# A change to a kernel

A Trainium2 kernel in raw Bass. Each change is traced through the code before it is run; then its result is given, and at the end why.

## The inputs

From the reference program:

~~~python
D_MODEL = 1024
BATCH = 1
SEQ = 1024
DEPTH = 1
HEAD_DIM = 64
BLOCK = 128
NEG_INF = -1e30
A_HEADS = 8
A_KV_HEADS = 2
A_WINDOW = 128
B_HEADS = 8
B_PATTERNS = ((128, 1), (512, 4), (2048, 16))
C_HEADS = 8
IDX_HEADS = 4
IDX_DIM = 64
TOPK_MAX = 256
D_HEADS = 8
N_BRANCH = 4
BRANCH_WIDTH = 8 * HEAD_DIM
N_ALIBI_HEADS = A_HEADS + B_HEADS + C_HEADS
D_FF = 2816
CONV_WIDTH = 3
LN_EPS = 1e-5
DEEPNORM_ALPHA = (2 * DEPTH) ** 0.25
DEEPNORM_BETA = (8 * DEPTH) ** -0.25
IN_SPLIT_SIZES = (
    A_HEADS * HEAD_DIM, A_KV_HEADS * HEAD_DIM, A_KV_HEADS * HEAD_DIM,
    B_HEADS * HEAD_DIM, B_HEADS * HEAD_DIM, B_HEADS * HEAD_DIM,
    C_HEADS * HEAD_DIM, HEAD_DIM, HEAD_DIM, IDX_HEADS * IDX_DIM, IDX_DIM, IDX_HEADS,
    D_HEADS * HEAD_DIM, D_HEADS * HEAD_DIM, D_HEADS * HEAD_DIM, D_HEADS,
)
IN_WIDTH = sum(IN_SPLIT_SIZES)
kernel_name = "hybrid_gated_parallel_mixer_deepnorm"
_drawn_inputs = setup_inputs
def setup_inputs(seed: int = 0) -> dict:
    key = jax.random.key(seed)
    ks = jax.random.split(key, 17)
    nrm = lambda k, shape, scale: jax.random.normal(k, shape, jnp.float32) * scale
    return {
        "x": nrm(ks[0], (BATCH, SEQ, D_MODEL), 1.0),
        "w_in": nrm(ks[1], (DEPTH, D_MODEL, IN_WIDTH), D_MODEL ** -0.5),
        "b_forget": jnp.linspace(1.0, 6.0, D_HEADS, dtype=jnp.float32)[None] + nrm(ks[2], (DEPTH, D_HEADS), 0.1),
        "sinks": nrm(ks[3], (DEPTH, A_HEADS), 0.5),
        "w_branch": nrm(ks[4], (DEPTH, N_BRANCH, BRANCH_WIDTH, D_MODEL), BRANCH_WIDTH ** -0.5),
        "w_gate": nrm(ks[5], (DEPTH, D_MODEL, N_BRANCH * D_MODEL), D_MODEL ** -0.5),
        "b_gate": nrm(ks[6], (DEPTH, N_BRANCH * D_MODEL), 0.1),
        "w_out": nrm(ks[7], (DEPTH, D_MODEL, D_MODEL), DEEPNORM_BETA * D_MODEL ** -0.5),
        "ln1_g": 1.0 + nrm(ks[8], (DEPTH, D_MODEL), 0.02),
        "ln1_b": nrm(ks[9], (DEPTH, D_MODEL), 0.02),
        "w_up": nrm(ks[10], (DEPTH, D_MODEL, D_FF), D_MODEL ** -0.5),
        "w_ffn_gate": nrm(ks[11], (DEPTH, D_MODEL, D_FF), D_MODEL ** -0.5),
        "conv_w": nrm(ks[12], (DEPTH, CONV_WIDTH, D_FF), CONV_WIDTH ** -0.5),
        "conv_b": nrm(ks[13], (DEPTH, D_FF), 0.02),
        "w_down": nrm(ks[14], (DEPTH, D_FF, D_MODEL), DEEPNORM_BETA * D_FF ** -0.5),
        "ln2_g": 1.0 + nrm(ks[15], (DEPTH, D_MODEL), 0.02),
        "ln2_b": nrm(ks[16], (DEPTH, D_MODEL), 0.02),
    }
def setup_inputs(seed=0):
    import zlib
    import numpy as np
    out = dict(_drawn_inputs(seed))
    spreads = {}
    factors = {'sinks': 6.62,
     'b_gate': 7.101,
     'ln1_g': 2.854,
     'ln1_b': 2.708,
     'conv_b': 8.0,
     'ln2_g': 2.863,
     'ln2_b': 2.858}
    for name, (base, spread) in spreads.items():
        noise = np.random.default_rng([zlib.crc32(name.encode()), seed]).standard_normal(out[name].shape)
        drawn = base * np.exp(spread * noise) if base else spread * noise
        out[name] = jnp.asarray(drawn.astype(out[name].dtype))
    for name, factor in factors.items():
        out[name] = (out[name] * factor).astype(out[name].dtype)
    return out
~~~

## The kernel

This version passes the check below. Parts that the changes do not touch are left out, as marked.

~~~python
import math
from contextlib import ExitStack
import numpy as np
import concourse.bass as bass
from concourse import mybir
F32 = mybir.dt.float32
F32R = mybir.dt.float32r
BF16 = mybir.dt.bfloat16
U32 = mybir.dt.uint32
U8 = mybir.dt.uint8
ALU = mybir.AluOpType
ACT = mybir.ActivationFunctionType
P = 128
D_MODEL = 1024
SEQ = 1024
NTOK = SEQ // P
NKT = D_MODEL // P
HALF = 512
HD = 64
# ... lines 20 to 23 left out
D_FF = 2816
NFF = D_FF // P
NCONV = 3
H_SLOTS = 8
LN_EPS = 1e-5
ALPHA = 2.0 ** 0.25
HUGE = 1e30
A, B, C, D = range(4)
# ... lines 32 to 44 left out
FIRST_TOPK = TOPK // P
SC_OFF = {}
# ... lines 47 to 51 left out
PT_SLOTS = 3
PROB_SLOTS = 3
# ... lines 54 to 66 left out
    def next(self, k=1):
        self.n += k
        return self.n
# ... lines 70 to 92 left out
BANK_OF = [sorted(set(_banks), key=_banks.index).index(g) for g in _banks]
# ... lines 94 to 145 left out
    at = {A: ((3, "q0", 0), (5, "q0", 1), (6, "q1", None)),
          C: ((8, "q0", 0), (14, "q0", 1), (16, "q1", None))}.get(
        br, ((3, "k0", 0), (6, "k0", 1), (10, "q0", 0), (14, "q", 1), (15, "q1", 0), (16, "k1", 0), (17, "k1", 1),
             (18, "v", 0), (21, "v", 1)))
# ... lines 150 to 174 left out
PRODUCTS = ([(0, 1), (1, 1), (0, 2), (1, 2)] + [(n, p) for n in range(2) for p in (6, 5, 7, 3, 4)]
            + [(n, p) for n in range(2, NFF) for p in (1, 6, 2, 5, 7, 3, 4)])
AT = {np_: q for q, np_ in enumerate(PRODUCTS)}
OP_SLOTS = 8
OP_EARLY = 4
OP_AHEAD = 6
# ... lines 181 to 190 stand in the diff
def pieces(n, size=HALF):
    return [(s, min(size, n - s)) for s in range(0, n, size)]
def build_layer(nc, x, w_in, b_forget, sinks, w_branch, w_gate, b_gate, w_out, ln1_g, ln1_b,
                w_up, w_ffn_gate, conv_w, conv_b, w_down, ln2_g, ln2_b, out):
    STEPS = steps()
    ctx = ExitStack()
    def sem(name):
        return ctx.enter_context(nc.semaphore(name))
    def sb(name, shape, dt=F32, scope=ctx):
        return scope.enter_context(nc.sbuf_tensor(name, shape, dt))
    with ctx:
        act_at = -(-nc.sbuf_base // 32) * 32
        act_hi = sb("act_hi", [P, NKT, SEQ], F32R)
        act_lo = sb("act_lo", [P, NKT, SEQ], F32R)
        w_raw = sb("w_raw", [P, 2, 1024])
        mid = sb("mid", [P, NKT, SEQ])
# ... lines 207 to 239 left out
        KB = 1024
        raw_at, wo_at = act_at + 64 * KB, mixer_at
        t23 = nc.alloc_sbuf_tensor_at("t23", [P, 4, 2, 2, HALF], F32R, offset=raw_at)
        gelu_s = nc.alloc_sbuf_tensor_at("gelu_s", [P, 2, SEQ], F32, offset=raw_at + 32 * KB)
        t4 = nc.alloc_sbuf_tensor_at("t4", [P, 2, 4, HALF], F32R, offset=raw_at + 40 * KB)
# ... lines 245 to 251 stand in the diff
        w_sum = nc.alloc_sbuf_tensor_at("w_sum", [P, 4, HALF], F32, offset=wo_at + 24 * KB)
        up_s = nc.alloc_sbuf_tensor_at("up_s", [P, SEQ], F32, offset=wo_at + 32 * KB)
# ... lines 254 to 269 stand in the diff
        chunk = [chunk2[:, 0:HALF], chunk2[:, HALF:1024]]
        obank = [obank2[:, 0:HALF], obank2[:, HALF:1024]]
        c_dram = nc.dram_tensor("c_forget", [HEADS, SEQ], F32, kind="Internal").ap()
# ... lines 273 to 278 stand in the diff
        late_params = sem("late_params")
# ... lines 280 to 289 left out
        turned_free = sem("turned_free")
# ... lines 291 to 294 left out
        t_lo = sem("t_lo")
# ... lines 296 to 299 left out
        op_lo = sem("op_lo")
        product_done = sem("product_done")
        first_taken = sem("first_taken")
        second_taken = sem("second_taken")
        combined = sem("combined")
        conv_set = sem("conv_set")
        conv_done = sem("conv_done")
        gelu_done = sem("gelu_done")
# ... lines 308 to 314 stand in the diff
        down_full = [sem(f"down_full{t}") for t in range(4)]
        down_free = [sem(f"down_free{t}") for t in range(4)]
# ... lines 317 to 340 left out
        split_done = sem("split_done")
# ... lines 342 to 345 left out
        ln_loaded = sem("ln_loaded")
        out_ready = sem("out_ready")
# ... lines 348 to 357 left out
        def stage(br):
            return mid[:, 3, :] if br in (B, D) else staged
        o_hi, o_lo = heads[:, 0:4, :], heads[:, 4:8, :]
# ... lines 361 to 367 stand in the diff
            if br == A:
# ... lines 369 to 384 left out
        def half_cols(h):
            return slice(h * HALF, (h + 1) * HALF)
# ... lines 387 to 395 left out
        def w_tile(src, c0, cols, kt=NKT):
# ... lines 397 to 464 left out
        def operand_source(n, p):
            if p in (1, 2):
                return up_raw[:, n % 2, (p - 1) * HALF:p * HALF]
            return gate_raw[:, n % 2, HALF:SEQ] if p == 4 else w_sum[:, SUM_OF[p], :]
        def product_place(n, p):
# ... lines 470 to 488 stand in the diff
            tiles, halves, splits, probs = (Tally(), Tally()), Tally(), Tally(), Tally()
# ... lines 490 to 694 left out
            for at, step in enumerate(STEPS):
# ... lines 696 to 819 left out
                elif kind == "up":
                    for q, (n, p) in enumerate(PRODUCTS):
# ... lines 822 to 845 left out
                        hi, lo = operand(q, 0), operand(q, 1)
                        for k in range(4):
                            cols = tokens_of(k)
                            for m, (w, part) in enumerate(((hi, 0), (hi, 1), (lo, 0))):
                                moving = tokens(p, part, k)
                                dst = place.rearrange("p (j t) -> p j t", t=P) if p in (6, 7) else place
                                last = nc.tensor.matmul(dst, w[:, cols], moving,
                                                        start=(p in (1, 6, 5) and k == 0 and m == 0),
                                                        stop=(k == 3 and m == 2),
# ... lines 855 to 889 stand in the diff
            ring = Tally()
            def load_weights(source):
                dram, kt, cols, _k = source
                g = ring.next() - 1
                if g >= 2:
                    sp.wait_ge(lo_ready, g - 1)
                at = 0
# ... lines 897 to 901 left out
            def load_up(n):
                sp.dma_start(up_raw[:, n % 2, :].rearrange("p (k c) -> p k c", c=P), w_tile(w_up[0], n * P, P)
                             ).then_inc(up_loaded[n % 2], 16)
            def load_gate(n):
# ... lines 906 to 915 stand in the diff
            def store_h(n):
# ... lines 917 to 928 stand in the diff
                sp.dma_start(mid[:, t, :], x[0, t * P:(t + 1) * P, :]).then_inc(x_loaded[t], 16)
            def forget_bias(h):
                if h == 0:
                    sp.wait_ge(c_stored, 16)
                sp.wait_ge(bias_used, h + 1)
                sp.dma_start((bias, dist)[h % 2][:, :], c_dram[h].partition_broadcast(P)
                             ).then_inc(c_bias[h % 2], 16)
            for step in STEPS[3:]:
# ... lines 937 to 957 left out
                if step[0] == "outproj":
                    for row, t in enumerate(ROWS):
                        sp.wait_ge(split_done, O_SPLITS + row + 1)
                        sp.dma_start(mid[:, row, :], x[0, t * P:(t + 1) * P, :]).then_inc(x_loaded[t], 16)
                    for n in range(2):
                        load_up(n)
                    for row, t in enumerate(ROWS):
                        if row == NTOK - 1:
                            sp.wait_ge(*outproj_done[0])
                            for n in range(2):
                                load_gate(n)
# ... lines 969 to 1005 stand in the diff
                sp.wait_ge(out_ready, NTOK + s)
                sp.dma_start(out[0, (NTOK - 1) * P:, half_cols(s)], mid[:, NTOK - 1, half_cols(s)]
                             ).then_inc(out_stored, 16)
            sp.wait_ge(out_stored, 16 * (NTOK + 1))
        @block.scalar
        def _(act):
# ... lines 1012 to 1041 left out
            def part(dst, src, func=ACT.Copy, **kw):
                nc.scalar.activation(dst, src, func, **kw).then_inc(act_part, 1)
# ... lines 1044 to 1057 left out
            def take_first(n):
                act.wait_ge(product_done, AT[n, 1] + 1)
                if n >= 2:
                    act.wait_ge(combined, 5 * (n - 2) + COMBINED[4])
                nc.scalar.activation(first_s[:, n % 2, :], product_place(n, 1), ACT.Copy).then_inc(first_taken, 1)
            def gelu(n):
                act.wait_ge(conv_done, n + 1)
                if n >= 2:
                    act.wait_ge(h_stored[n % 2], 16 * (n // 2))
                elif n == 0:
                    act.wait_ge(t_lo, 16)
                    act.wait_ge(x1_stored[NTOK - 2], 16)
# ... lines 1070 to 1089 stand in the diff
                last = nc.scalar.activation(prob_slot(br, u)[:, 0:n], prob_slot(br, u)[:, 0:n], ACT.Exp,
                                            bias=att_stat(0, u), scale=-1.0, accum_out=att_stat(1, u))
                if u % 2 == 1:
                    if br == A:
                        last = nc.scalar.activation(att_pair(2, u // 2), att_pair(0, u // 2), ACT.Exp,
                                                    bias=sink[:, h:h + 1])
                    last.then_inc(exp_done, 1)
# ... lines 1097 to 1179 left out
            for step in STEPS:
# ... lines 1181 to 1296 left out
                elif kind == "outproj":
# ... lines 1298 to 1303 left out
                    def x1_hi(row):
# ... lines 1305 to 1314 left out
                        else:
                            if j == 0:
                                act.wait_ge(lo_ready, len(ring_list))
                            else:
                                act.wait_ge(t_lo, 4 * j)
# ... lines 1320 to 1325 left out
                    for row in range(NTOK):
                        tiles[(row + 1) % 2].next()
                        if row >= 1:
# ... lines 1329 to 1335 stand in the diff
                    operands(AT[0, 5])
                    x1_hi(NTOK - 1)
                elif kind == "up":
                    for q in range(2, len(PRODUCTS)):
# ... lines 1340 to 1350 left out
                        elif p == 3:
# ... lines 1352 to 1354 left out
                            act.wait_ge(second_taken, n + 1)
                            act.wait_ge(combined, 5 * n + COMBINED[3])
                            if n >= 1:
                                act.wait_ge(h_ready, n)
                            nc.scalar.activation(conv_s[:, :], up_s[:, :], ACT.Identity, scale=convw[:, 2, n:n + 1],
# ... lines 1360 to 1388 stand in the diff
            def own(ins):
                ins.then_inc(pool_step, 1)
                pool.wait_ge(pool_step, own_steps.next())
            def split_weights(n=1):
                for _ in range(n):
# ... lines 1394 to 1396 left out
                    nc.gpsimd.tensor_tensor(split_into(1, g), w_raw[:, g % 2, 0:kt * cols],
                                            split_into(0, g).bitcast(F32),
                                            ALU.subtract).then_inc(lo_ready, 1)
            ops = Tally()
            def operands(last):
                while ops.n <= min(last, len(PRODUCTS) - 1):
                    q = ops.next() - 1
                    pool.wait_ge(op_hi, q + 1)
                    nc.gpsimd.tensor_tensor(operand(q, 1), operand_source(*PRODUCTS[q]), operand(q, 0).bitcast(F32),
                                            ALU.subtract).then_inc(op_lo, 1)
# ... lines 1407 to 1413 stand in the diff
                                        base=0, pattern=[[-1, P]], channel_multiplier=1))
# ... lines 1415 to 1436 left out
            for step in STEPS:
# ... lines 1438 to 1460 left out
                if step[0] == "outproj":
                    for j in range(4):
                        if j == 3:
                            operands(AT[0, 5])
                        for i, p in enumerate((6, 5, 7, 4)):
                            pool.wait_ge(t_hi, 4 * j + i + 1)
                            nc.gpsimd.tensor_tensor(token_block(p, 1, j), t_source(p, 2 * j + 1),
                                                    token_block(p, 0, j).bitcast(F32), ALU.subtract).then_inc(t_lo, 1)
                        if j >= 1:
                            operands(2 * j - 1)
# ... lines 1471 to 1480 stand in the diff
            chunks, obanks, parts, own_steps = Tally(), Tally(), Tally(), Tally()
            tiles, halves, pts, exps_done, keys = (Tally(), Tally()), Tally(), Tally(), Tally(), Tally()
            def own(ins):
                ins.then_inc(vec_step, 1)
                dve.wait_ge(vec_step, own_steps.next())
# ... lines 1486 to 1730 left out
            def v_lo():
                for c in range(2):
                    t = chunk_in().rearrange("p (t h c) -> p t h c", h=2, c=HD)
                    b = slice(4 * c, 4 * c + 4)
                    lo_part(v_view[:, b, :, HD:P], t, v_view[:, b, :, 0:HD]).then_inc(chunk_free, 1)
            def lo_part(dst, src, hi, waits=1):
# ... lines 1737 to 1770 stand in the diff
                    q = summed.next() - 1
                    n, p = PRODUCTS[q]
# ... lines 1773 to 1775 left out
                    a1, a2, b1, b2 = up[:, 0:HALF], up[:, HALF:SEQ], gate[:, 0:HALF], gate[:, HALF:SEQ]
                    s5, s6, s7, s3 = (w_sum[:, k, :] for k in range(4))
                    if n >= 1:
                        dve.wait_ge(op_lo, AT[n - 1, {6: 5}.get(p, p)] + 1)
# ... lines 1780 to 1806 left out
            for step in STEPS:
# ... lines 1808 to 1992 left out
                elif kind == "up":
# ... lines 1994 to 2002 left out
                    for q in range(4, len(PRODUCTS)):
# ... lines 2004 to 2027 left out
                        elif p == 4:
# ... lines 2029 to 2033 left out
                            for back in (1, 2):
                                ins = nc.vector.scalar_tensor_tensor(
                                    conv_s[:, back:SEQ], up_s[:, 0:SEQ - back],
                                    convw[:, NCONV - 1 - back, n:n + 1], conv_s[:, back:SEQ], ALU.mult, ALU.add)
                                if back == 1:
# ... lines 2039 to 2083 stand in the diff
    out = []
    pv, banks = 0, 2
# ... lines 2086 to 2111 left out
~~~

## The check

Each version is built for the chip and then run in the instruction-level simulator with its race detector on. The run must end, and the outputs must be finite and agree with the reference within bounds. A version can fail by a data race, a semaphore race, a deadlock, NaN or inf, wrong values, a read of memory that it has not written, or a refusal by the build. The simulator fills memory that was never written with NaN and refuses most reads of bytes that still belong to an earlier tile.

## Change 1, to the kernel above

~~~diff
--- before.py
+++ after.py
@@ -181,10 +181,20 @@
 SUM_OF = {5: 0, 6: 1, 7: 2, 3: 3}
 COMBINED = {6: 1, 5: 2, 7: 3, 3: 4, 4: 5}
 LAST = NFF - 1
-DN_SLOTS = 6
-DN_AHEAD = 4
-DN_TAIL = 5
-NORMED = [NFF + 5 + 4 * t for t in range(4)]
+KFF = NFF // 2
+DN_PRODUCTS = (6, 1, 7, 2, 4, 5, 3)
+DN_PLACE = {6: 0, 7: 0, 4: 0, 3: 0, 1: 1, 2: 1, 5: 1}
+NDOWN = KFF * len(DN_PRODUCTS)
+DN_ADDED = {6: ((1, 0),), 1: ((0, 1), (1, 0), (1, 1)), 7: ((1, 1),), 2: ((0, 0),), 4: ((0, 1),),
+            5: ((1, 1), (1, 0)), 3: ((1, 0),)}
+DN_FIRST = ((6, (1, 0)), (1, (0, 1)), (1, (1, 1)), (2, (0, 0)))
+NORMED = [5 * KFF + 2 + 3 * t for t in range(4)]
+DN_SUM = {5: 0, 6: 1, 7: 2, 3: 3, 4: 3}
+DN_SLOTS = 12
+DN_RAW = 4
+DN_AHEAD = 8
+DN_TAIL = 6
+ROWS_AT = [12, 14, 16, 18, 3, 5, 7, 9]
 T_MADE = {5: 1, 6: 2, 7: 3, 4: 4}
 ROWS = [t + 4 * u for t in range(4) for u in range(2)]
 OUT_ORDER = [(row, range(s, s + 4)) for s in (0, 4) for row in range(2)] + [(row, range(NKT)) for row in range(2, NTOK)]
@@ -245,7 +255,7 @@
         h_in = nc.alloc_sbuf_tensor_at("h_in", [P, 2, NKT, SEQ], F32, offset=act_at)
         op_early = nc.alloc_sbuf_tensor_at("op_early", [P, OP_EARLY, 2, HALF], F32R, offset=wo_at + 64 * KB)
         up_raw = nc.alloc_sbuf_tensor_at("up_raw", [P, 2, 1024], F32, offset=wo_at + 80 * KB)
-        dn_hi = nc.alloc_sbuf_tensor_at("dn_hi", [P, 2, 1024], F32R, offset=wo_at + 88 * KB)
+        dn_hi = nc.alloc_sbuf_tensor_at("dn_hi", [P, 4, HALF], F32R, offset=wo_at + 88 * KB)
         t_sum = nc.alloc_sbuf_tensor_at("t_sum", [P, 2, HALF], F32, offset=wo_at + 97 * KB)
         op_late = nc.alloc_sbuf_tensor_at("op_late", [P, OP_SLOTS - OP_EARLY, 2, HALF], F32R, offset=wo_at)
         gate_raw = nc.alloc_sbuf_tensor_at("gate_raw", [P, 2, 1024], F32, offset=wo_at + 16 * KB)
@@ -254,16 +264,17 @@
         gate_s = nc.alloc_sbuf_tensor_at("gate_s", [P, SEQ], F32, offset=wo_at + 36 * KB)
         conv_s = nc.alloc_sbuf_tensor_at("conv_s", [P, SEQ], F32, offset=wo_at + 40 * KB)
         first_s = nc.alloc_sbuf_tensor_at("first_s", [P, 2, HALF], F32, offset=wo_at + 44 * KB)
-        dn_raw = nc.alloc_sbuf_tensor_at("dn_raw", [P, 2, 1024], F32, offset=wo_at + 48 * KB)
-        dn_more = nc.alloc_sbuf_tensor_at("dn_more", [P, 2, 2, 1024], F32R, offset=wo_at + 64 * KB)
-        dn_last = nc.alloc_sbuf_tensor_at("dn_last", [P, 2, 2, 1024], F32R, offset=raw_at + 40 * KB)
-        dn_lo = nc.alloc_sbuf_tensor_at("dn_lo", [P, 2, 1024], F32R, offset=wo_at + 56 * KB)
+        row_stat = nc.alloc_sbuf_tensor_at("row_stat", [P, NTOK, 24], F32, offset=wo_at + 44 * KB)
+        dn_raw = nc.alloc_sbuf_tensor_at("dn_raw", [P, DN_RAW, HALF], F32, offset=wo_at + 48 * KB)
+        dn_more = nc.alloc_sbuf_tensor_at("dn_more", [P, 4, 2, HALF], F32R, offset=wo_at + 64 * KB)
+        dn_last = nc.alloc_sbuf_tensor_at("dn_last", [P, 4, 2, HALF], F32R, offset=raw_at + 40 * KB)
+        dn_lo = nc.alloc_sbuf_tensor_at("dn_lo", [P, 4, HALF], F32R, offset=wo_at + 56 * KB)
+        dn_sums = nc.alloc_sbuf_tensor_at("dn_sums", [P, 4, HALF], F32, offset=wo_at + 56 * KB)
         projection = ExitStack()
         wo_late = sb("wo_late", [P, 2, 4, D_MODEL], F32R, projection)
         wo_early = sb("wo_early", [P, 2, 4, D_MODEL], F32R, projection)
         projection.close()
         ln_gb = {1: (bias, dist), 2: (conv_s, up_s)}
-        h_hi, h_lo = act_hi[:, :, 0:HALF], act_lo[:, :, 0:HALF]
         pair = [ctx.enter_context(nc.psum_tensor(f"pair{k}", [P, 1024], F32)) for k in range(2)]
         chunk2 = ctx.enter_context(nc.psum_tensor("chunk2", [P, 1024], F32))
         obank2 = ctx.enter_context(nc.psum_tensor("obank2", [P, 1024], F32))
@@ -273,6 +284,7 @@
         merged_dram = nc.dram_tensor("merged_sum", [len(SPILLED), P, SEQ], F32, kind="Internal").ap()
         x1_dram = nc.dram_tensor("x1_rows", [SEQ, D_MODEL], F32, kind="Internal").ap()
         h_dram = nc.dram_tensor("hidden", [D_FF, SEQ], F32, kind="Internal").ap()
+        down_dram = nc.dram_tensor("down_sums", [NFF, P, 4 * HALF], F32, kind="Internal").ap()
         x_loaded = [sem(f"x_loaded{t}") for t in range(NTOK)]
         forget_set = sem("forget_set")
         params_loaded = sem("params_loaded")
@@ -308,7 +320,10 @@
         h_ready = sem("h_ready")
         h_stored = [sem(f"h_stored{k}") for k in range(2)]
         h_loaded = [sem(f"h_loaded{k}") for k in range(H_SLOTS)]
-        dn_loaded = [sem(f"dn_loaded{k}") for k in range(2)]
+        dn_loaded = [sem(f"dn_loaded{k}") for k in range(DN_RAW)]
+        sum_loaded = sem("sum_loaded")
+        down_summed = sem("down_summed")
+        sums_stored = [[sem(f"sums_stored{k}{s}") for s in range(2)] for k in range(2)]
         dn_hi_ready = sem("dn_hi_ready")
         dn_lo_ready = sem("dn_lo_ready")
         down_used = sem("down_used")
@@ -361,7 +376,9 @@
         ring_list = []
         split_order = []
         tile_released = []
-        def ln_stat(t):
+        def ln_stat(t, which):
+            if which == 2:
+                return row_stat[:, t, :]
             return stat[:, 16 + 24 * (t % 2):40 + 24 * (t % 2)]
         def prob_slot(br, u):
             k, w = u // 2 % PROB_SLOTS, u % 2
@@ -470,19 +487,35 @@
             w = n % 2
             return (pair[1][:, half_cols(w)], pair[0][:, half_cols(w)], obank[w])[PLACE[p]]
         outproj_done = []
+        SUM_STEPS = ({5: 2, 7: 2}, {2: 2, 5: 1, 7: 1}, {2: 2, 5: 2})
+        early_down = [(LAST, p) for p in (2, 5, 7, 3)]
         def x_bank(n):
             return (chunk, obank)[n // 2 % 2][n % 2]
         def h_slot(n):
-            return h_in[:, n // 4 % 2, n % 4, HALF:SEQ]
-        down_banks = (pair[1], chunk2, obank2, pair[0])
+            return h_in[:, n // 4 % 2, n % 4, 0:HALF]
+        def h_parts(n):
+            s = n % H_SLOTS
+            return [both[:, 4 + s, 0:HALF] if s < 4 else both[:, s - 4, HALF:SEQ] for both in (act_hi, act_lo)]
+        down_places = ((pair[1][:, half_cols(0)], pair[1][:, half_cols(1)], chunk[0], chunk[1]),
+                       (pair[0][:, half_cols(0)], pair[0][:, half_cols(1)], obank[0], obank[1]))
+        def down_reads(i, t):
+            return sum(len(DN_ADDED[p]) for p in DN_PRODUCTS[:i + 1])
         def down_released(n):
-            return (down_full[3], 2) if n == NFF - 1 else (down_used, n + (n < NFF))
+            i, k = n // KFF, n % KFF
+            return (down_full[3], i + 1) if k == KFF - 1 else (down_used, n - i + 1)
         def down_weights(n):
             s = n % DN_SLOTS
-            if s < 2:
+            if s < 4:
                 return dn_hi[:, s, :], dn_lo[:, s, :]
-            both = (dn_more, dn_last)[s // 2 - 1]
-            return both[:, s % 2, 0, :], both[:, s % 2, 1, :]
+            both = (dn_more, dn_last)[s // 4 - 1]
+            at = (s + 2 * (s < 8)) % 4
+            return both[:, at, 0, :], both[:, at, 1, :]
+        def summed_tile(n):
+            if n == LAST:
+                return [w_sum[:, 0:2, :], w_sum[:, 2:4, :]]
+            if n == LAST - 1:
+                return [tile[:, 0, :].rearrange("p (s x) -> p s x", s=2) for tile in (gate_raw, up_raw)]
+            return [dn_sums[:, 0:2, :], dn_sums[:, 2:4, :]]
         @block.tensor
         def _(pe):
             ring, chunks, obanks, pvs = Tally(), Tally(), Tally(), Tally()
@@ -855,35 +888,36 @@
                                                         skip_group_check=p in (2, 7, 4, 3))
                         last.then_inc(product_done, 1)
                 elif kind == "down":
-                    for half in range(2):
-                        together = NFF - DN_TAIL * half
-                        order = [(t, (k,), (0, HALF)) for k in range(together) for t in range(4)]
-                        order += [(t, range(together, NFF), (s,)) for t in range(4 * half) for s in (0, HALF)]
+                    for at_product, p in enumerate(DN_PRODUCTS):
+                        banks = down_places[DN_PLACE[p]]
+                        together = KFF - DN_TAIL if p == DN_PRODUCTS[-1] else KFF
+                        order = [(t, (k,)) for k in range(together) for t in range(4)]
+                        order += [(t, range(together, KFF)) for t in range(4) if together < KFF]
                         rows = {}
-                        for t, ks, ss in order:
-                            if ks[0] == 0 and half == 0:
-                                pe.wait_ge(*((second_taken, NFF), (turned_free, 4), (combined, 5 * LAST + COMBINED[3]),
-                                             (combined, 5 * NFF))[t])
+                        for t, ks in order:
+                            if ks[0] == 0 and at_product == 0:
+                                pe.wait_ge(*((second_taken, NFF) if t < 2 else (turned_free, 4)))
+                            elif ks[0] == 0 and at_product == 1:
+                                pe.wait_ge(combined, 5 * NFF)
                             elif ks[0] == 0:
-                                pe.wait_ge(down_free[t], 1)
+                                pe.wait_ge(down_free[t], down_reads(at_product - 2, t))
                             for k in ks:
-                                n = half * NFF + k
+                                n = at_product * KFF + k
                                 if k not in rows:
                                     pe.wait_ge(dn_hi_ready, n + 1)
                                     pe.wait_ge(dn_lo_ready, n + 1)
                                     pe.wait_ge(split_done, splits.next())
                                     rows[k] = down_weights(n)
                                 hi, lo = rows[k]
-                                slot = n % H_SLOTS
-                                for s in ss:
-                                    for m, (l, r) in enumerate(((h_hi, hi), (h_hi, lo), (h_lo, hi))):
-                                        last = nc.tensor.matmul(down_banks[t][:, s:s + HALF],
-                                                                l[:, slot, t * P:(t + 1) * P], r[:, s:s + HALF],
-                                                                start=(k == 0 and m == 0),
-                                                                stop=(k == NFF - 1 and m == 2))
-                                    if k == NFF - 1:
-                                        last.then_inc(down_full[t], 1)
-                                if t == 3 and k < together and k < NFF - 1:
+                                h_hi, h_lo = h_parts(n)
+                                for m, (l, r) in enumerate(((h_hi, hi), (h_hi, lo), (h_lo, hi))):
+                                    last = nc.tensor.matmul(banks[t], l[:, t * P:(t + 1) * P], r,
+                                                            start=(p in (6, 1, 5, 3) and k == 0 and m == 0),
+                                                            stop=(k == KFF - 1 and m == 2),
+                                                            skip_group_check=p in (7, 4, 2))
+                                if k == KFF - 1:
+                                    last.then_inc(down_full[t], 1)
+                                elif t == 3 and k < together:
                                     last.then_inc(down_used, 1)
         @block.sync
         def _(sp):
@@ -906,10 +940,33 @@
                 sp.dma_start(gate_raw[:, n % 2, :].rearrange("p (k c) -> p k c", c=P),
                              w_tile(w_ffn_gate[0], n * P, P)).then_inc(gate_loaded[n % 2], 16)
             def load_down(n):
-                k = n % NFF
-                if n >= 2:
-                    sp.wait_ge(dn_lo_ready, n - 1)
-                sp.dma_start(dn_raw[:, n % 2, :], w_down[0, k * P:(k + 1) * P, :]).then_inc(dn_loaded[n % 2], 16)
+                p, k = DN_PRODUCTS[n // KFF], n % KFF
+                if n >= DN_RAW:
+                    sp.wait_ge(dn_lo_ready, n - DN_RAW + 1)
+                if p in (1, 2, 4):
+                    row = (k + (p != 1) * KFF) * P
+                    src = w_down[0, row:row + P, half_cols(p == 4)]
+                else:
+                    sp.wait_ge(sums_stored[k % 2][DN_SUM[p] // 2], 16 * (k // 2 + 1))
+                    src = down_dram[k, :, half_cols(DN_SUM[p])]
+                sp.dma_start(dn_raw[:, n % DN_RAW, :], src).then_inc(dn_loaded[n % DN_RAW], 16)
+            def load_sum_inputs(n):
+                if n >= 1:
+                    sp.wait_ge(down_summed, 4 * n)
+                flat = t_sum[:, :, :].rearrange("p s x -> p (s x)")
+                if n < KFF:
+                    sp.dma_start(flat, w_down[0, n * P:(n + 1) * P, :]).then_inc(sum_loaded, 16)
+                    sp.dma_start(dn_raw[:, 0:2, :].rearrange("p s x -> p (s x)"),
+                                 w_down[0, (n + KFF) * P:(n + KFF + 1) * P, :]).then_inc(sum_loaded, 16)
+                else:
+                    k = n - KFF
+                    sp.wait_ge(h_stored[k % 2], 16 * (k // 2 + 1))
+                    sp.dma_start(flat, h_dram[k * P:(k + 1) * P, :]).then_inc(sum_loaded, 16)
+            def store_sums(n):
+                sp.wait_ge(down_summed, 4 * (n + 1))
+                for s, tile in enumerate(summed_tile(n)):
+                    sp.dma_start(down_dram[n, :, s * SEQ:(s + 1) * SEQ].rearrange("p (s x) -> p s x", s=2), tile
+                                 ).then_inc(sums_stored[n % 2][s], 16)
             def store_out(t):
                 sp.wait_ge(out_ready, t + 1)
                 sp.dma_start(out[0, t * P:(t + 1) * P, :], mid[:, t, :]).then_inc(out_stored, 16)
@@ -917,12 +974,17 @@
                 sp.wait_ge(h_ready, n + 1)
                 sp.dma_start(h_dram[n * P:(n + 1) * P, :], gelu_s[:, n % 2, :]).then_inc(h_stored[n % 2], 16)
             def load_h(n):
-                half, k = n // NFF, n % NFF
+                p, k = DN_PRODUCTS[n // KFF], n % KFF
                 if n >= H_SLOTS:
                     sp.wait_ge(split_done, DOWN_SPLITS + n - H_SLOTS + 1)
-                sp.wait_ge(h_stored[k % 2], 16 * (k // 2 + 1))
-                sp.dma_start(h_slot(n), h_dram[k * P:(k + 1) * P, half_cols(half)]
-                             ).then_inc(h_loaded[n % H_SLOTS], 16)
+                if p in (1, 2, 3):
+                    row = k + (p != 1) * KFF
+                    sp.wait_ge(h_stored[row % 2], 16 * (row // 2 + 1))
+                    src = h_dram[row * P:(row + 1) * P, half_cols(p == 3)]
+                else:
+                    sp.wait_ge(sums_stored[(KFF + k) % 2][DN_SUM[p] // 2], 16 * ((KFF + k) // 2 + 1))
+                    src = down_dram[KFF + k, :, half_cols(DN_SUM[p])]
+                sp.dma_start(h_slot(n), src).then_inc(h_loaded[n % H_SLOTS], 16)
             load_weights(ring_sources(STEPS[1])[0])
             ring.next()
             for t in range(4, NTOK):
@@ -969,37 +1031,45 @@
                         sp.wait_ge(x1_ready, row + 1)
                         sp.dma_start(x1_dram[t * P:(t + 1) * P, :], mid[:, row, :]).then_inc(x1_stored[row], 16)
                 if step[0] == "up":
-                    load_down(0)
-                    load_down(1)
+                    sp.wait_ge(t_lo, 16)
+                    load_sum_inputs(0)
                     for n in range(NFF):
                         if n + 2 < NFF:
                             sp.wait_ge(op_lo, AT[n, 4] + 1)
                             load_up(n + 2)
                             load_gate(n + 2)
                         if n == LAST:
-                            sp.wait_ge(product_done, AT[LAST, 5] + 1)
+                            sp.wait_ge(product_done, AT[LAST, 1] + 1)
                             for m in range(H_SLOTS):
                                 load_h(m)
-                        else:
+                        if n >= 1:
+                            load_sum_inputs(n)
+                            store_sums(n - 1)
+                        if n == KFF + 1:
+                            for m in range(DN_RAW):
+                                load_down(m)
+                        if n < LAST:
                             store_h(n)
                 if step[0] == "down":
-                    for n in range(2 * NFF):
-                        if n + 2 < 2 * NFF:
-                            load_down(n + 2)
-                        if n + H_SLOTS < 2 * NFF:
-                            load_h(n + H_SLOTS)
-                        if n == 3:
+                    for n in range(NDOWN):
+                        if n + DN_RAW < NDOWN:
+                            load_down(n + DN_RAW)
+                        if n >= 1 and n + H_SLOTS <= NDOWN:
+                            load_h(n + H_SLOTS - 1)
+                        if n == 1:
                             store_h(LAST)
-                        if n - 4 in NORMED:
-                            store_out(NORMED.index(n - 4))
-                        t = n - 4
-                        if 0 <= t < NTOK:
+                            store_sums(LAST)
+                        if n in ROWS_AT:
+                            t = ROWS_AT.index(n)
                             sp.wait_ge(product_done, len(PRODUCTS))
                             sp.wait_ge(x1_stored[ROWS.index(t)], 16)
                             if t >= 6:
+                                sp.wait_ge(down_summed, 4 * NFF)
                                 for k in range(2):
                                     sp.wait_ge(h_stored[k], 16 * (NFF // 2))
                             sp.dma_start(mid[:, t, :], x1_dram[t * P:(t + 1) * P, :]).then_inc(x_loaded[t], 16)
+                        if n - 9 in NORMED:
+                            store_out(NORMED.index(n - 9))
             for t in range(4, NTOK - 1):
                 store_out(t)
             for s in range(2):
@@ -1070,20 +1140,22 @@
                     act.wait_ge(x1_stored[NTOK - 1], 16)
                 nc.scalar.activation(gelu_s[:, n % 2, :], conv_s[:, :], ACT.Gelu_apprx_tanh).then_inc(gelu_done, 1)
             def split_down(n):
-                act.wait_ge(dn_loaded[n % 2], 16 * (n // 2 + 1))
+                act.wait_ge(dn_loaded[n % DN_RAW], 16 * (n // DN_RAW + 1))
                 if n >= DN_SLOTS:
                     act.wait_ge(*down_released(n - DN_SLOTS))
-                elif n >= 2:
-                    act.wait_ge(product_done, len(PRODUCTS))
-                nc.scalar.activation(down_weights(n)[0], dn_raw[:, n % 2, :], ACT.Copy).then_inc(dn_hi_ready, 1)
-            def ln_root(t):
+                elif n >= 4:
+                    act.wait_ge(product_done, len(PRODUCTS) if n >= 6 else AT[LAST, 1] + 1)
+                nc.scalar.activation(down_weights(n)[0], dn_raw[:, n % DN_RAW, :], ACT.Copy).then_inc(dn_hi_ready, 1)
+            def ln_root(t, which):
                 act.wait_ge(vec_part, vparts.next())
-                part(ln_stat(t)[:, 4:5], ln_stat(t)[:, 3:4], ACT.Sqrt)
+                part(ln_stat(t, which)[:, 4:5], ln_stat(t, which)[:, 3:4], ACT.Sqrt)
             def split_h(n):
                 if n >= H_SLOTS:
                     act.wait_ge(*down_released(n - H_SLOTS))
+                elif n in (0, 4):
+                    act.wait_ge(product_done, AT[LAST, 5 if n else 2] + 1)
                 act.wait_ge(h_loaded[n % H_SLOTS], 16 * (n // H_SLOTS + 1))
-                part(h_hi[:, n % H_SLOTS, :], h_slot(n))
+                part(h_parts(n)[0], h_slot(n))
             def exps(br, pr, u):
                 h, e, i, k0, n = units_of(br, pr)[u]
                 act.wait_ge(pair_free[0], tiles[0].next())
@@ -1329,7 +1401,7 @@
                             x1_hi(row - 1)
                         if row == NTOK - 1:
                             take_first(0)
-                        ln_root(row)
+                        ln_root(row, 1)
                         if row in (5, 6):
                             operands(2 * row - 9)
                     take_first(1)
@@ -1360,29 +1432,31 @@
                                                  bias=convb[:, n:n + 1]).then_inc(conv_set, 1)
                         elif p == 4:
                             if n == LAST:
-                                split_h(2)
-                                split_h(3)
+                                for m in range(2, 6):
+                                    split_h(m)
                             if n in (0, LAST):
                                 gelu(n)
-                        if (n, p) in ((LAST - 1, 6), (LAST - 1, 5)):
-                            split_down(p == 5)
+                        if (n, p) in early_down:
+                            split_down(early_down.index((n, p)))
                 elif kind == "down":
                     for n in range(4, H_SLOTS):
-                        split_h(n)
-                    act.wait_ge(h_ready, NFF)
-                    act.dma_start(conv_s[:, :], ln2_g[0].partition_broadcast(P)).then_inc(ln_loaded, 16)
-                    act.dma_start(up_s[:, :], ln2_b[0].partition_broadcast(P)).then_inc(ln_loaded, 16)
-                    for n in range(2, DN_AHEAD):
+                        if n >= 6:
+                            split_h(n)
                         split_down(n)
-                    for n in range(2 * NFF):
-                        if n + DN_AHEAD < 2 * NFF:
+                    assert DN_AHEAD == H_SLOTS and len(early_down) == 4
+                    for n in range(NDOWN):
+                        if n + DN_AHEAD < NDOWN:
                             split_down(n + DN_AHEAD)
-                        if n + H_SLOTS < 2 * NFF:
+                        if n + H_SLOTS < NDOWN:
                             split_h(n + H_SLOTS)
-                        if n + 3 in NORMED:
-                            ln_root(NORMED.index(n + 3))
+                        if n == 2 * KFF:
+                            act.wait_ge(h_ready, NFF)
+                            act.dma_start(conv_s[:, :], ln2_g[0].partition_broadcast(P)).then_inc(ln_loaded, 16)
+                            act.dma_start(up_s[:, :], ln2_b[0].partition_broadcast(P)).then_inc(ln_loaded, 16)
+                        if n - 1 in NORMED:
+                            ln_root(NORMED.index(n - 1), 2)
                     for t in range(4, NTOK):
-                        ln_root(t)
+                        ln_root(t, 2)
         @block.gpsimd
         def _(pool):
             ring, sums, own_steps = Tally(), Tally(), Tally()
@@ -1407,7 +1481,11 @@
             def split_down(n):
                 pool.wait_ge(dn_hi_ready, n + 1)
                 hi, lo = down_weights(n)
-                nc.gpsimd.tensor_tensor(lo, dn_raw[:, n % 2, :], hi.bitcast(F32),
+                if n == 0:
+                    for s in range(2):
+                        pool.wait_ge(sums_stored[0][s], 16 * (LAST // 2))
+                        pool.wait_ge(sums_stored[1][s], 16 * (LAST // 2))
+                nc.gpsimd.tensor_tensor(lo, dn_raw[:, n % DN_RAW, :], hi.bitcast(F32),
                                         ALU.subtract).then_inc(dn_lo_ready, 1)
             own(nc.gpsimd.memset(ident[:], 0.0))
             own(nc.gpsimd.affine_select(out=ident[:], in_=ident[:], compare_op=ALU.not_equal, fill=1.0,
@@ -1471,10 +1549,8 @@
                 if step[0] == "up":
                     for q in range(len(PRODUCTS)):
                         operands(q)
-                        if PRODUCTS[q] in ((LAST, 6), (LAST, 2)):
-                            split_down(PRODUCTS[q][1] == 2)
                 if step[0] == "down":
-                    for n in range(2, 2 * NFF):
+                    for n in range(NDOWN):
                         split_down(n)
         @block.vector
         def _(dve):
@@ -1737,34 +1813,74 @@
                 for _ in range(waits):
                     act_wrote()
                 return nc.vector.scalar_tensor_tensor(dst, src, 1.0, hi.bitcast(F32), ALU.mult, ALU.subtract)
-            def ln_partial(t, s):
-                own(nc.vector.bn_stats(ln_stat(t)[:, 8 + 6 * s:14 + 6 * s], mid[:, t, half_cols(s)]))
-            def ln_variance(t):
-                st = ln_stat(t)
+            def ln_partial(t, s, which):
+                own(nc.vector.bn_stats(ln_stat(t, which)[:, 8 + 6 * s:14 + 6 * s], mid[:, t, half_cols(s)]))
+            def ln_variance(t, which):
+                st = ln_stat(t, which)
                 own(nc.vector.bn_aggr(st[:, 0:2], st[:, 8:20]))
                 nc.vector.tensor_scalar(st[:, 3:4], st[:, 1:2], LN_EPS, None, ALU.add).then_inc(vec_part, 1)
-            def ln_sums(t):
-                ln_partial(t, 0)
-                ln_partial(t, 1)
-                ln_variance(t)
+            def ln_sums(t, which):
+                ln_partial(t, 0, which)
+                ln_partial(t, 1, which)
+                ln_variance(t, which)
             def centred(t, which, cols=slice(0, SEQ)):
-                return nc.vector.scalar_tensor_tensor(mid[:, t, cols], mid[:, t, cols], ln_stat(t)[:, 0:1],
-                                                      ln_gb[which][0][:, cols], ALU.subtract, ALU.mult)
-            def ln_inverse(t):
+                return nc.vector.scalar_tensor_tensor(mid[:, t, cols], mid[:, t, cols],
+                                                      ln_stat(t, which)[:, 0:1], ln_gb[which][0][:, cols], ALU.subtract, ALU.mult)
+            def ln_inverse(t, which):
                 act_wrote()
-                own(nc.vector.reciprocal(ln_stat(t)[:, 2:3], ln_stat(t)[:, 4:5]))
+                own(nc.vector.reciprocal(ln_stat(t, which)[:, 2:3], ln_stat(t, which)[:, 4:5]))
             def scaled(t, which, cols=slice(0, SEQ)):
-                return nc.vector.scalar_tensor_tensor(mid[:, t, cols], mid[:, t, cols], ln_stat(t)[:, 2:3],
-                                                      ln_gb[which][1][:, cols], ALU.mult, ALU.add)
+                return nc.vector.scalar_tensor_tensor(mid[:, t, cols], mid[:, t, cols],
+                                                      ln_stat(t, which)[:, 2:3], ln_gb[which][1][:, cols], ALU.mult, ALU.add)
             def layer_norm(t, which):
-                ln_sums(t)
+                ln_sums(t, which)
                 own(centred(t, which))
-                ln_inverse(t)
+                ln_inverse(t, which)
                 return scaled(t, which)
             def split_h(n):
-                lo_part(h_lo[:, n % H_SLOTS, :], h_slot(n), h_hi[:, n % H_SLOTS, :]).then_inc(split_done, 1)
+                hi, lo = h_parts(n)
+                lo_part(lo, h_slot(n), hi).then_inc(split_done, 1)
             def minus(dst, a, b, op=ALU.subtract):
                 return nc.vector.scalar_tensor_tensor(dst, a, 1.0, b, ALU.mult, op)
+            def operand_sums():
+                for n in range(NFF):
+                    first, out = t_sum[:, :, :], summed_tile(n)
+                    if n < KFF:
+                        second = dn_raw[:, 0:2, :]
+                        dve.wait_ge(sum_loaded, 32 * (n + 1))
+                    else:
+                        second = gelu_s[:, n % 2, :].rearrange("p (s x) -> p s x", s=2)
+                        dve.wait_ge(sum_loaded, 16 * (KFF + n + 1))
+                        dve.wait_ge(h_ready, n + 1)
+                    if n == LAST:
+                        dve.wait_ge(op_lo, AT[LAST, 3] + 1)
+                    elif n >= 1:
+                        for s in range(2):
+                            dve.wait_ge(sums_stored[(n - 1) % 2][s], 16 * ((n - 1) // 2 + 1))
+                    if n == LAST - 1:
+                        dve.wait_ge(op_lo, AT[n, 4] + 1)
+                    (a1, b1), (a2, b2) = ([tile[:, s, :] for s in range(2)] for tile in (first, second))
+                    s5, s6, s7, s_last = (out[s // 2][:, s % 2, :] for s in range(4))
+                    if n < KFF:
+                        minus(s5, b1, b2, ALU.add).then_inc(down_summed, 1)
+                    else:
+                        minus(s5, b1, a1).then_inc(down_summed, 1)
+                    yield
+                    if n < KFF:
+                        minus(s7, a1, b1).then_inc(down_summed, 1)
+                    else:
+                        minus(s7, b2, b1).then_inc(down_summed, 1)
+                    yield
+                    dve.wait_ge(down_summed, 4 * n + 1)
+                    if n < KFF:
+                        minus(s6, s5, a1).then_inc(down_summed, 1)
+                    else:
+                        minus(s6, b2, s5).then_inc(down_summed, 1)
+                    yield
+                    dve.wait_ge(down_summed, 4 * n + 3)
+                    minus(s_last, a2, s6).then_inc(down_summed, 1)
+                    yield
+            summing = operand_sums()
             summed = Tally()
             def weight_sums(last):
                 while summed.n <= min(last, len(PRODUCTS) - 1):
@@ -2039,45 +2155,65 @@
                                     own(ins)
                             ins.then_inc(conv_done, 1)
                         weight_sums(q + OP_AHEAD + 1)
+                        for _step in range(SUM_STEPS[min(max(n - 1, 0), 1) + (n == LAST)].get(p, 0) if n else 0):
+                            next(summing)
+                    split_h(4)
+                    split_h(5)
                     gated_h(LAST)
                 elif kind == "down":
-                    def residual(t, s=None):
-                        dve.wait_ge(x_loaded[t], 48)
-                        dve.wait_ge(down_full[t % 4], 2 * (t // 4) + (2 if s is None else 1 + s))
-                        cols = slice(0, SEQ) if s is None else half_cols(s)
-                        nc.vector.scalar_tensor_tensor(mid[:, t, cols], mid[:, t, cols], ALPHA,
-                                                       down_banks[t % 4][:, cols],
-                                                       ALU.mult, ALU.add).then_inc(down_free[t % 4], 1)
-                        dve.wait_ge(down_free[t % 4], t // 4 + 1 + (s or 0))
-                    for n in range(4, H_SLOTS):
+                    def add_product(i, t):
+                        p = DN_PRODUCTS[i]
+                        place = down_places[DN_PLACE[p]][t]
+                        dve.wait_ge(down_full[t], i + 1)
+                        for tokens_half, s in DN_ADDED[p]:
+                            row = mid[:, 4 * tokens_half + t, half_cols(s)]
+                            if (p, (tokens_half, s)) in DN_FIRST:
+                                dve.wait_ge(x_loaded[4 * tokens_half + t], 48)
+                                nc.vector.scalar_tensor_tensor(row, row, ALPHA, place, ALU.mult, ALU.add
+                                                               ).then_inc(down_free[t], 1)
+                            else:
+                                minus(row, row, place, ALU.add).then_inc(down_free[t], 1)
+                    def added(t):
+                        dve.wait_ge(down_free[t], adds[t])
+                    adds = [0] * 4
+                    for _step in range(4):
+                        next(summing)
+                    for n in range(6, H_SLOTS):
                         split_h(n)
-                    for n in range(2 * NFF):
-                        if n == NFF - 1:
-                            for t in range(4):
-                                residual(t)
-                        if n + H_SLOTS < 2 * NFF:
+                    for n in range(NDOWN):
+                        if n + H_SLOTS < NDOWN:
                             split_h(n + H_SLOTS)
-                        if n + 4 in NORMED:
-                            ln_sums(NORMED.index(n + 4))
-                        if n + 3 in NORMED:
+                        i, t = n // KFF - 1, n % KFF
+                        if i >= 0 and t < 4:
+                            if i >= 1:
+                                added(t)
+                            add_product(i, t)
+                            adds[t] = down_reads(i, t)
+                        if n in NORMED:
+                            t = NORMED.index(n)
+                            added(t)
+                            ln_sums(t, 2)
+                        if n - 1 in NORMED:
                             dve.wait_ge(ln_loaded, 64)
-                            own(centred(NORMED.index(n + 3), 2))
-                            ln_inverse(NORMED.index(n + 3))
-                        if n + 2 in NORMED:
-                            scaled(NORMED.index(n + 2), 2).then_inc(out_ready, 1)
-                    for t in range(4, NTOK - 1):
-                        residual(t)
-                        layer_norm(t, 2).then_inc(out_ready, 1)
-                    t = NTOK - 1
-                    for s in range(2):
-                        residual(t, s)
-                        ln_partial(t, s)
-                    ln_variance(t)
-                    for s in range(2):
-                        own(centred(t, 2, half_cols(s)))
-                    ln_inverse(t)
-                    for s in range(2):
-                        scaled(t, 2, half_cols(s)).then_inc(out_ready, 1)
+                            own(centred(NORMED.index(n - 1), 2))
+                            ln_inverse(NORMED.index(n - 1), 2)
+                        if n - 2 in NORMED:
+                            scaled(NORMED.index(n - 2), 2).then_inc(out_ready, 1)
+                    for t in range(4, NTOK):
+                        added(t - 4)
+                        ln_partial(t, 1, 2)
+                    for t in range(4, NTOK):
+                        add_product(len(DN_PRODUCTS) - 1, t - 4)
+                        adds[t - 4] = down_reads(len(DN_PRODUCTS) - 1, t - 4)
+                        added(t - 4)
+                        ln_partial(t, 0, 2)
+                        ln_variance(t, 2)
+                        cols = [half_cols(s) for s in range(2)] if t == NTOK - 1 else [slice(0, SEQ)]
+                        for c in cols:
+                            own(centred(t, 2, c))
+                        ln_inverse(t, 2)
+                        for c in cols:
+                            scaled(t, 2, c).then_inc(out_ready, 1)
 def bank_closes(br, j, c):
     return BANK_EDGE[j][1] and c == len(group_chunks(br, j)) - 1
 def released_chunks():
~~~

### Trace

1. The diff, hunk by hunk.
 - Constants: NDOWN = 77 and the tables `DN_PRODUCTS`, `DN_PLACE`, `DN_ADDED`, `DN_FIRST`, `DN_SUM`, `ROWS_AT`; 12 weight slots.
 - Buffers: `dn_hi`, `dn_lo`, `dn_raw`, `dn_more` and `dn_last` in half rows; new `row_stat` over `first_s`, and `dn_sums` over `dn_lo`.
 - DRAM `down_dram`; semaphores `dn_loaded` x4, `sum_loaded`, `down_summed`, `sums_stored` 2x2.
 - Helpers: `ln_stat`, `h_slot`, `h_parts`, `down_places`, `down_released`, `down_weights`, `summed_tile`.
 - PE: seven products of 11 rows over four banks each.
 - SP: sum inputs, sum stores, new loads and row reload times.
 - ACT, Pool: moved splits, new waits.
 - DVE: `operand_sums`, `add_product`, new norm schedule.

2. Algebra. Let A11 = w[ff0,col0], A21 = w[ff0,col1], A12 and A22 be the ff1 halves; B11 and B12 are h[ff0] over token halves 0 and 1, B21 and B22 those of ff1. For n<11 the sums are s5=A21+A22, s7=A11-A21, s6=s5-A11, last=A12-s6. For h: s5=B12-B11, s7=B22-B12, s6=B22-s5, last=B21-s6. These are Winograd's operands with the fourth negated. `load_down` gives 1:A11, 2:A12, 4:A22, 3:last; `load_h` gives 1:B11, 2:B21, 3:B22, 4:last. Matches.

3. Are outputs assembled correctly? Place 0 holds M6, then M6+M7, then M6+M7+M4, then a fresh M3; place 1 holds M1, M1+M2, then a fresh M5. (0,0)=M1+M2; (0,1)=M1+M6+M7+M4; (1,0)=M6+M1+M5+M3; (1,1)=M1+M6+M7+M5. All four are right. `DN_FIRST` scales each quarter once, on its first add: (1,0) by 6, (0,1) and (1,1) by 1, (0,0) by 2. The starts at 6, 1, 5, 3 clear one full bank each, and 7, 4, 2 add onto set bits, as the PSUM page of the Trainium skill describes.

4. PSUM reuse. `down_reads` is 1,4,5,6,7,9,10. Product i≥2 waits for `down_reads(i-2)`: 7 waits 1, 2 waits 4, 4 waits 5, 5 waits 6, 3 waits 7. Each place is therefore read before its next write, and DVE reads one place while PE fills the other. First use: pair[1] waits `second_taken` NFF, chunk waits `turned_free` 4, place 1 waits `combined` 5*NFF, the strongest wait the old code used.

5. Release counts. In each of the first six products `down_used` rises 10 times, and k=10 counts on `down_full[3]`. `n - i + 1` for n=11i+k is 10i+k+1, correct. In the last product only k=0..4 count; `split_h(76)` asks for n=68 (k=2), `split_down(76)` for n=64. Neither needs a missing count. The tail holds rows 71..76, six of eight h slots.

6. Activation area. Raw h slots use blocks 0..3, tokens 0:512, of `act_hi` and `act_lo`; parts use blocks 4..7, 0:512 (s<4) and blocks 0..3, 512: (s≥4). Disjoint. Last-tile order is 1,6,2,5,7,3,4, q=147..153. Loads wait for product 1, parts 0..3 for product 2, parts 4..7 for product 5. Whether B12's place is read no later than product 5 depends on `tokens`, whose lines are left out. Sizes fit: t23 plus t4 hold 48 KiB, three of the four made operands (16 KiB each), leaving product 5's for that block.

7. `dn_more`. Slots 4,5 map to positions 2,3, over early op slots 2,3. If operand slots are q%8, q=147 is slot 3 and q=152,153 are slots 0,1. Waiting for `AT[LAST,1]+1`=148 frees positions 2,3; n≥6 waits for all 154. `dn_last` over t4 begins at n=8, also after all.

8. Does `dn_lo` collide with `dn_sums`? `dn_sums` serves tiles 0..19. Pool waits at n=0 for 16*10 on all four `sums_stored`: even reaches tile 18, odd tile 19. Closed. Tile 20 uses slot 0 of `gate_raw` and `up_raw`, after `op_lo` ≥ AT[20,4]+1; its last load was for n=20. Tile 21 uses `w_sum` after `op_lo` AT[21,3]+1, covering all four sums.

9. Sum pipeline by hand. DVE steps: n=1 gives 4, n=2..21 give 4 each, so 84 for tiles 0..20; down adds 4 for tile 21. `sum_loaded` is 32(n+1) up to 352, then 16(n+12), equal to `16 * (KFF + n + 1)`. SP reloads `t_sum` only after `down_summed` 4n. `load_down` begins at n=12, past tile 10's last read of `dn_raw`. Stores of one parity are sequential, since tile n waits for n-1 stored; before 21, tile 20 waited for 19. No count can be met by two different sets of DMAs.

10. Can tile n-1 at (n,2) wait for its own `h_ready`? It needs `h_ready` n, incremented by DVE's `gated_h(n-1)`, whose position is left out. ACT waits for the same count at p==3, so it falls before that stage; the printed lines do not show whether it precedes the end of p==2. This stays an open risk. The read of `gelu_s` itself is ahead of `conv_done` n+2 in DVE's FIFO, which ACT's overwrite by gelu(n+1) requires.

11. Correction to step 10: slot n%2 for tile n-1 is overwritten by gelu(n+1), which waits `conv_done` n+2, issued at (n+1,4), later than the sums at (n,2..7). Same conclusion.

12. Entry to down. SP n=1 issues load_down(5), load_h(8), store_h(21), store_sums(21). DVE does gated_h(21), then tile 21, then split_h(6). ACT's split_down(4),(5) need only SP n=0,1 and Pool's first splits. load_h(10) needs tile 21 stored and comes at n=3, after its issue. No cycle.

13. Steady state. ACT and DVE both take split_h(n+8) before the norm action at n-1 in NORMED, so `act_part` order agrees. DVE at 11(i-1)+t needs releases only up to that index, below the 11i at which PE needs the adds. The cycle stays open.

14. Row reloads. `mid` starts 8 KiB past `raw_at`: rows 0..5 lie under t23, rows 6,7 under `gelu_s`. All reloads wait for 154 products; t≥6 also waits for `down_summed` 88 and both `h_stored` 176. Rows 4..7 are issued at 3,5,7,9 for DVE n=11; rows 0..3 at 12..18 for n=22.

15. Norm. Row 0 at n=57 follows M4's add at n=55; rows 1..3 at 60,63,66 follow 56..58. Each waits `added`. `row_stat` is 768 bytes over `first_s`, dead by then. The gain and bias DMAs follow `h_ready` NFF, and `ln_loaded` 64 is awaited. Rows 4..7 take statistics of half 1 after M5 and half 0 after M3. `store_out` at 66,69,72,75 waits on DVE iterations 59,62,65,68, whose h loads were issued by 60,63,66,69, and the weight loads that ACT takes before them by 63,66,69,72.

16. Legality: Pool touches only SBUF, each DVE instruction has at most one PSUM input, each matmul output is 512 fp32 in one bank. Eight semaphores are added; the total cannot be formed.

17. Weighing. No printed line gives a fault. The riskiest new access is Pool's `dn_lo` write over `dn_sums`, closed by the four `sums_stored` waits of 16*(LAST//2). The unseen `gated_h` position and `tokens` layout leave some doubt, a hang or a race. The forecast is a pass.

Verdict before the run: it passes the check (chance of passing: 80 in 100).

### Result

The version passed the check. It also gave the right result on a Trainium2 chip.

## Why change 1 passed

A near version failed with a semaphore race:

~~~text
SemaphoreRace: SP (I-13303) increments semaphore 166:sums_stored from 640 to 656 and is not ordered after Pool (I-18376)'s wait for it >= 640, which can be met by SP (I-13278) (incremented it to 624), SP (I-13279) (incremented it to 640) and also by SP (I-13279) (incremented it to 640) and this update: on hardware the wait may pass after either.
~~~

From that version to this one (the hunks that bear on the fault; 2 others are left out):

~~~diff
--- before.py
+++ after.py
@@ -324,5 +324,5 @@
         sum_loaded = sem("sum_loaded")
         down_summed = sem("down_summed")
-        sums_stored = sem("sums_stored")
+        sums_stored = [[sem(f"sums_stored{k}{s}") for s in range(2)] for k in range(2)]
         dn_hi_ready = sem("dn_hi_ready")
         dn_lo_ready = sem("dn_lo_ready")
@@ -967,5 +967,5 @@
                 for s, tile in enumerate(summed_tile(n)):
                     sp.dma_start(down_dram[n, :, s * SEQ:(s + 1) * SEQ].rearrange("p (s x) -> p s x", s=2), tile
-                                 ).then_inc(sums_stored, 16)
+                                 ).then_inc(sums_stored[n % 2][s], 16)
             def store_out(t):
                 sp.wait_ge(out_ready, t + 1)
@@ -1483,5 +1483,7 @@
                 hi, lo = down_weights(n)
                 if n == 0:
-                    pool.wait_ge(sums_stored, 32 * (LAST - 1))
+                    for s in range(2):
+                        pool.wait_ge(sums_stored[0][s], 16 * (LAST // 2))
+                        pool.wait_ge(sums_stored[1][s], 16 * (LAST // 2))
                 nc.gpsimd.tensor_tensor(lo, dn_raw[:, n % DN_RAW, :], hi.bitcast(F32),
                                         ALU.subtract).then_inc(dn_lo_ready, 1)
@@ -1853,8 +1855,9 @@
                     if n == LAST:
                         dve.wait_ge(op_lo, AT[LAST, 3] + 1)
-                    elif n == LAST - 1:
+                    elif n >= 1:
+                        for s in range(2):
+                            dve.wait_ge(sums_stored[(n - 1) % 2][s], 16 * ((n - 1) // 2 + 1))
+                    if n == LAST - 1:
                         dve.wait_ge(op_lo, AT[n, 4] + 1)
-                    elif n >= 1:
-                        dve.wait_ge(sums_stored, 32 * n)
                     (a1, b1), (a2, b2) = ([tile[:, s, :] for s in range(2)] for tile in (first, second))
                     s5, s6, s7, s_last = (out[s // 2][:, s % 2, :] for s in range(4))
~~~

The riskiest access is Pool's first write of `dn_lo`, which shares bytes with `dn_sums`, the source of tiles 0 to 19's stores.

In the near version all stores raised one `sums_stored`, and Pool waited for `32 * (LAST - 1)` = 640, the total through tile 19. At tile 20, DVE took `elif n == LAST - 1:` and skipped its wait on the stores. Tile 20's stores could therefore be in flight with tile 19's. The message shows it: increments to 624 and 640, then a further SP update from 640 to 656, all able to meet the same wait. That these are the stores of tiles 19 and 20 follows from the counts; the message does not name tiles.

Here each parity and half has its own semaphore, and Pool waits for 160 on all four: even through tile 18, odd through tile 19. DVE's `elif n >= 1:` branch now waits for tile n-1 also at n = 20. The even count was already awaited at 160 before tile 19's sums, so tile 20's increment to 176 cannot help to reach it. Tile 20's sums wait for tile 19, so tile 21's odd increment cannot either.

The rule comes from the message; the DMA page of the Trainium skill gives the same hazard for DMAs that share a semaphore.

The trace in hindsight. The forecast was right. Steps 8 and 9 together decided it: step 8 counts the four waits at 160, and step 9 gives "tile n waits for n-1 stored; before 21, tile 20 waited for 19", which keeps later increments out of those counts. Step 17 credits the four waits alone, though DVE's wait for tile 18's stores is needed too.

Step 11 is false: "slot n%2 for tile n-1" should be slot (n-1)%2, the slot that gelu(n+1) overwrites. Its conclusion holds.

Steps 6, 7 and 10 rested on left-out lines: the layout behind `tokens`, the operand slots taken as q%8, and the place of `gated_h`. The pass shows no hang or race from them in the simulator, and the chip run gave the right result.

To carry over. When several in-flight DMA stores raise a semaphore on which another engine waits for a count short of their total, check for every trip, the special last ones included, that the earlier stores on it were awaited before the next is issued, or that the next is issued after the other engine's wait. Look for an `elif` that swaps that wait for another.
